# A change to a kernel

A Trainium2 kernel in raw Bass. Each change is traced through the code before it is run; then its result is given, and at the end why.

## The inputs

From the reference program:

~~~python
D_MODEL = 1024
BATCH = 1
SEQ = 512
DEPTH = 1
HEAD_DIM = 64
RET_HEADS = 8
DSA_HEADS = 8
RET_WIDTH = RET_HEADS * HEAD_DIM
DSA_WIDTH = DSA_HEADS * HEAD_DIM
MIX_WIDTH = RET_WIDTH + DSA_WIDTH
IDX_HEADS = 8
IDX_DIM = 64
TOPK_MAX = 256
RET_CHUNK = 128
Q_BLOCK = 128
D_FF = 2816
CONV_WIDTH = 3
ROPE_THETA = 10000.0
EPS = 1e-6
IN_SIZES = (RET_WIDTH, RET_WIDTH, RET_WIDTH, RET_WIDTH,
            DSA_WIDTH, HEAD_DIM, HEAD_DIM,
            IDX_HEADS * IDX_DIM, IDX_DIM, IDX_HEADS)
IN_WIDTH = 4 * RET_WIDTH + DSA_WIDTH + 2 * HEAD_DIM + IDX_HEADS * IDX_DIM + IDX_DIM + IDX_HEADS
DEPTH_2 = 2
N_A_LAYERS = DEPTH_2 // 2
N_B_LAYERS = DEPTH_2 - N_A_LAYERS
HGRN_EXPAND = 128
HGRN_HEADS = D_MODEL // HGRN_EXPAND
HGRN_DK = HGRN_EXPAND
HGRN_DV = D_MODEL // HGRN_HEADS
HGRN_D_KEY = HGRN_HEADS * HGRN_DK
HGRN_D_VAL = HGRN_HEADS * HGRN_DV
HGRN_CHUNK = 64
NSA_HEADS = 16
NSA_KV_HEADS = 4
NSA_GROUP = NSA_HEADS // NSA_KV_HEADS
N_BRANCH = 3
CMP_BLOCK = 32
def setup_inputs(seed=0):
    out = dict(first_inputs(seed))
    for name, value in second_inputs(seed + 1).items():
        if name != "x":
            out[name + "_2"] = value
    return out
def setup_inputs(seed=0):
    import zlib
    import numpy as np
    out = dict(_drawn_inputs(seed))
    spreads = {}
    factors = {'mix_norm_post': 3.308,
     'ffn_norm_pre': 3.174,
     'ffn_norm_post': 4.669,
     'conv_b': 6.691,
     'ada_b_2': 3.399,
     'norm_mix_2': 8.0,
     'norm_ffn_2': 8.0,
     'hgrn_out_norm_2': 8.0,
     'kv_ada_b_2': 8.0,
     'kv_norm_2': 27.059,
     'nsa_k_norm_2': 25.988,
     'cmp_pos_2': 30.129,
     'nsa_q_norm_2': 27.963}
    for name, (base, spread) in spreads.items():
        noise = np.random.default_rng([zlib.crc32(name.encode()), seed]).standard_normal(out[name].shape)
        drawn = base * np.exp(spread * noise) if base else spread * noise
        out[name] = __import__('jax').numpy.asarray(drawn.astype(out[name].dtype))
    for name, factor in factors.items():
        out[name] = (out[name] * factor).astype(out[name].dtype)
    return out
~~~

## The kernel

This version passes the check below. Parts that the changes do not touch are left out, as marked.

~~~python
from contextlib import ExitStack
import numpy as np
import concourse.bass as bass
from concourse import mybir
F32 = mybir.dt.float32
F32R = mybir.dt.float32r
I8 = mybir.dt.int8
ALU = mybir.AluOpType
ACT = mybir.ActivationFunctionType
AX = mybir.AxisListType.X
P = 128
S = 512
NT = S // P
D = 1024
KT = D // P
HD = 64
RH = 8
TOPK = 128
# ... lines 19 to 31 left out
HALF = 512
MAP = 16512
PIECE = 1024
ROWS_IN = 16 * 16
VEC_ROWS = [("mix_norm_pre", 8), ("ffn_norm_pre", 8), ("norm_mix_2", 16), ("norm_ffn_2", 16), ("kv_norm_2", 8), ("c_2", 8)]
def shape_constants():
# ... lines 38 to 59 left out
    return {"c_small": small.astype(f), "c_decay": decay.astype(f).reshape(P, RH * S),
            "c_masks": np.stack(masks, 1).astype(f)}
def build(nc, io, out):
    ctx = ExitStack()
    with ctx:
# ... lines 65 to 70 left out
        arena = sb("arena", [P, 28160])
# ... lines 72 to 78 left out
        w0_hi = over("w0_hi", [P, 2, PIECE], KT * S + 21824)
        w0_lo = over("w0_lo", [P, 2, PIECE], KT * S + 21824 + 2 * PIECE)
# ... lines 81 to 86 left out
        ada_acc = sb("ada_acc", [P, 2, HALF])
# ... lines 88 to 95 left out
        stat = sb("stat", [P, 256])
        fac = sb("fac", [P, 96])
        small2 = sb("small2", [P, 1040])
        junk = sb("junk", [P, D])
        junk2 = junk[:, HALF:D]
# ... lines 101 to 109 left out
        def carve(sizes):
            at, got = 0, []
            for n in sizes:
                got.append(arena[:, at:at + n])
                at += n
            assert at <= 28160, at
            return got
# ... lines 117 to 119 left out
        names = """consts_in x_in rows_in out_norm_in cmp_pos_in row_in out_done c_act_done ones_done norm_rms xn_ready
            x_ready mod_ready rope_done decayed ret_pv rel_used picked ret_square ret_rms mixed_ready p_ready
# ... lines 122 to 128 left out
        def plan_bank(key, bank=None, counted=True):
            if bank is None:
                bank = turn[0]
                turn[0] = (bank + 1) % 8
            assert key not in bank_use, key
            bank_use[key] = (bank, bank_fills[bank], bank_frees[bank])
            bank_fills[bank] += counted
            bank_frees[bank] += 1
        FULL, FREE = bank_full, bank_free
        def open_bank(key):
            b, _, free = bank_use[key]
            if free > 0:
                nc.tensor.wait_ge(FREE[b], free)
            return ps[:, b]
        def filled(eng, key):
            b, fill, _ = bank_use[key]
            eng.wait_ge(FULL[b], fill + 1)
            return ps[:, b]
        def full(key):
            return FULL[bank_use[key][0]]
        def free(key):
            return FREE[bank_use[key][0]]
        def evacuated(eng, key):
            b, _, f = bank_use[key]
            eng.wait_ge(FREE[b], f + 1)
        def own_order(eng, own):
# ... lines 155 to 158 left out
            def after(but=0):
                if count[0] > but:
                    eng.wait_ge(own, count[0] - but)
            return step, after
# ... lines 163 to 169 left out
        def arrived(eng, key, halves=(0, 1)):
            slot, counts = unit_at[key]
            for h in halves:
                eng.wait_ge(landed[2 * slot + h], counts[h])
            return ring[:, slot]
# ... lines 175 to 178 left out
            def half(h):
                return (lambda sl: in_halves(sl, 4, width)[:, h, :, at:at + n],
                        w[h * HALF:(h + 1) * HALF, c0:c0 + n].rearrange("(k p) n -> p k n", p=P))
            return [half(0)], [half(1)]
        def together(*loads):
            return [sum((load[h] for load in loads), []) for h in range(2)]
        down_groups = [(0, 4), (4, 4), (8, 4), (12, 4), (16, 4), (20, 2)]
# ... lines 186 to 193 stand in the diff
                plan_bank(("xT", i, kt))
        def plan_tok_gemm(name, pieces_of, n_units):
            for u in range(n_units):
                for t in range(NT):
                    plan_bank((name, u, t))
                unit((name, u), pieces_of(u), ("bank", (name, u, NT - 1)))
        ADA_W = [io["ada_w_2"][m] for m in range(4)] + [io["kv_ada_w_2"]]
# ... lines 201 to 228 left out
        def plan_ffn(i, w_up, w_down):
            for u in range(FFN_UNITS):
                for j in range(4):
                    plan_bank(("up", i, u, j))
# ... lines 233 to 238 left out
                for m, j in ada_after.get((i, u - 1), []):
                    plan_bank(("ada", m, j))
            for m, j in ada_after.get((i, FFN_UNITS - 1), []):
                plan_bank(("ada", m, j))
            for j in range(8):
                plan_bank(("down", i, j))
# ... lines 245 to 253 left out
            for mj in ada_down.get(i, []):
                plan_bank(("ada",) + mj)
        def plan_out(name, w, n_in=KT):
            for kt in range(n_in):
                plan_bank((name, "T", kt))
            for u in range(2):
                for t in range(NT):
                    plan_bank((name, u, t))
                plan_split_unit((name, u), columns(w, u * 512, 512), (name, u, NT - 1))
        def plan_attention(name, n_units, okeys):
            for i in range(n_units + 3):
                if i < n_units:
                    plan_bank((name, "S", i), i % 2)
                if 2 <= i < n_units + 2:
                    plan_bank((name, "T", i - 2), 2 + i % 2)
                if i >= 3 and (i - 3) % 8 < 2:
                    g, odd = (i - 3) // 8, (i - 3) % 8
                    plan_bank((name, "O", g, odd), 4 + 2 * (g % 2) + odd, counted=False)
        plan_norm(0)
        P1_PIECES = [(k, q) for k in range(len(P1_ORDER)) for q in range(4)]
        for k, name in enumerate(P1_ORDER):
            loads, at = [], 0
            total = sum(n for _, n in P1[name])
            for c0, n in P1[name]:
                loads.append(columns(w_in, c0, n, at, total))
                at += n
            for t in range(NT):
                plan_bank((name, t), 4 * (k % 2) + t)
# ... lines 282 to 295 stand in the diff
            if h < RH:
                for m in range(NT):
                    plan_bank(("ret_s", h, m), m)
            if h == 1:
                for t in range(NT):
                    plan_bank(("ret_o", t), 4 + t)
        DSA_UNITS = [(t, h) for t in range(NT) for h in range(RH)]
# ... lines 303 to 311 left out
        for key in H_UNITS:
            name, u = key
            for j in range(4):
                plan_bank((name, u, j))
# ... lines 316 to 319 left out
        for h in range(HH + 1):
            if h < HH:
                for lv in range(LEVELS + 1):
                    plan_bank(("diag", h, lv), lv % 4)
                for b in range(2):
                    plan_bank(("far", h, b), 4 + b)
            if h >= 1:
                plan_bank(("ho", h - 1), 6 + h % 2)
# ... lines 328 to 332 left out
        for j in range(4):
            plan_bank(("kvc", j))
# ... lines 335 to 338 left out
        for kv in range(2):
            for j in range(2):
                plan_bank(("cmp1", kv, j))
# ... lines 342 to 344 left out
        plan_bank("cmp2")
        plan_bank("cmpT")
        for t in range(NT):
            for j in range(5):
                plan_bank(("nT", t, j))
        GROUPS = [(t, kp) for t in range(NT) for kp in range(2)]
        for i in range(len(GROUPS) + 2):
            if i < len(GROUPS):
                plan_bank(("cS", i), i % 4)
            if 1 <= i <= len(GROUPS):
                plan_bank(("cT", i - 1), 4 + i % 2)
            if i >= 2:
                plan_bank(("cO", i - 2), 6 + i % 2)
        NSA_GROUPS = [(t, kp, br) for t in range(NT) for kp in range(2) for br in range(2)]
        plan_attention("nsa", 8 * len(NSA_GROUPS), None)
        for m, j in ADA_LATE:
            plan_bank(("ada", m, j))
            ada_unit(m, j)
# ... lines 363 to 370 stand in the diff
              "kk": a_kk.rearrange("p (q k n) -> p q k n", q=2, k=2)}
        rk_pair = [T1["rk"], tiles4(a_xn[:, 0:2048])]
        rv_tok, rg_tok = tiles4(a_rv), tiles4(a_rg)
        av_tok = a_av.rearrange("p (k n) -> p k n", k=5)
# ... lines 375 to 381 stand in the diff
        y1 = arena[:, 4096:8192].rearrange("p (k n) -> p k n", k=4)
        f_xn, f_hid, f_tmp = carve([4096, FT * S, 8 * S])
        hid = f_hid.rearrange("p (k n) -> p k n", k=FT)
        ftmp = f_tmp.rearrange("p (j n) -> p j n", j=8)
        hid_hi = x_hi[:, 0:4, :]
        hid_lo = x_hi[:, 4:8, :]
        yf = tiles4(f_xn)
        (h_v, h_sg, h_q, h_k, h_g, h_d0, h_at) = carve([4096, 4096, 4096, 4096, 4096, 3584, 4096])
# ... lines 390 to 396 left out
        k1 = small2[:, 0:512].rearrange("p (s n) -> p s n", s=4)
        q1 = small2[:, 512:1024].rearrange("p (s n) -> p s n", s=4)
        tot = small2[:, 1024:1032]
        y2 = tiles4(h_q)
        (n_xn, n_raw, n_qn, n_qr, n_k, n_v, n_hkv, n_vc) = carve([4096, 6144, 4096, 4096, 2048, 2048, 4096, 1024])
# ... lines 402 to 409 left out
        h1 = small2[:, 0:496].rearrange("p (kv n h i) -> p kv n h i", kv=2, n=2, h=4)
        kc_raw = small2[0:NCMP, 496:752]
        kc_tok = small2[0:NCMP, 752:1008].rearrange("p (h d) -> p h d", h=4)
        kc_t = small2[:, 0:256].rearrange("p (c q i) -> p c q i", c=2, q=2)
# ... lines 414 to 434 left out
        NORM_OUT = {
# ... lines 436 to 451 left out
        def dsa_unit(i):
            t, h = DSA_UNITS[i]
            n = (t + 1) * P
            return dict(q=T1["aq"][:, h // 2, t * P:(t + 1) * P], k=T1["kk"][:, h % 2, 0, 0:n], n=n,
                        bias=strip[:, 3 * P:] if t == 0 else sel_bias[t - 1],
                        v=lambda b: a_av[:, b * HD:b * HD + P], slot=h)
# ... lines 458 to 466 left out
        neg_max = stat[:, 160:164]
# ... lines 468 to 484 left out
        def _(sp):
            sp.wait_ge(s["x_in"], 16)
            for n, (pieces, _) in enumerate(units):
# ... lines 488 to 497 left out
        def _(pool):
# ... lines 499 to 501 left out
            g.memset(a_kk, 0.0).then_inc(s["zero_done"], 1)
# ... lines 503 to 509 left out
            def add_to_x(stage, y, keys=None):
                for t in (0, 1):
# ... lines 512 to 517 left out
                    g.tensor_tensor(x_tok[:, t], x_tok[:, t], y[:, t], ALU.add).then_inc(s["x_ready"], 1)
            filled(pool, ("rg", NT - 1))
            g.memset(a_xn[:, 0:2048], 0.0).then_inc(s["zero_done"], 1)
# ... lines 521 to 583 left out
            for i in range(len(NSA_GROUPS)):
# ... lines 585 to 590 left out
                g.tensor_tensor(w, w, n_tmp[:, i % 2], ALU.add).then_inc(s["nsa_added"], 1)
# ... lines 592 to 595 left out
        def _(act):
            a = nc.scalar
            step, after = own_order(act, s["act_step"])
# ... lines 599 to 625 left out
            def norm(i):
# ... lines 627 to 633 left out
                a.activation(stat[:, 4:8], stat[:, 0:4], ACT.Sqrt, scale=1.0 / D, bias=eps[:, :]).then_inc(s["norm_rms"], 1)
# ... lines 635 to 637 left out
            def norm_out(i):
                if i in MIXER_NORM:
                    if i:
                        act.wait_ge(s["mod_ready"], MOD_READY[NORM_MOD[i]])
                    _, gain, shift = NORM_OUT[i][0]
# ... lines 643 to 649 left out
                if i in FFN_NORM:
                    if i >= 2:
                        act.wait_ge(s["mod_ready"], MOD_READY[NORM_MOD[i]])
                    _, gain, shift = NORM_OUT[i][0]
# ... lines 654 to 670 left out
            def post_rms(i, y, keys):
                for t in range(NT):
                    for _, tt, key in keys:
                        if tt == t:
                            evacuated(act, key)
                    step(a.activation(junk[:, 0:1024], y[:, t], ACT.Square, accum_out=stat[:, 16 + t:17 + t]))
                    after()
                a.activation(stat[:, 20:24], stat[:, 16:20], ACT.Sqrt, scale=1.0 / D, bias=eps[:, :]).then_inc(s["y_rms"], 1)
            def high(key, src, to=w_hi):
                if key in highs:
                    return
                highs.add(key)
# ... lines 683 to 686 left out
            def out_parts(n, name):
                for kind, i in OUT_STEPS:
# ... lines 689 to 691 left out
                    else:
                        w = arrived(act, (name, i // 4), ((i % 4) // 2,))
# ... lines 694 to 719 left out
            def ffn(i):
                for u in range(FFN_UNITS):
                    w = arrived(act, ("up", i, u), (0,))
                    for q in range(4):
                        if q == 2:
                            arrived(act, ("up", i, u), (1,))
# ... lines 726 to 731 left out
                for g, (k0, n) in enumerate(down_groups):
                    w = arrived(act, ("down", i, g), (0,))
                    for k in range(k0, k0 + n):
                        if k == k0 + n // 2:
                            arrived(act, ("down", i, g), (1,))
# ... lines 737 to 759 left out
            def pt_out(eng, e, name, i):
                unit_of, _, (_, _, PT), base = ATT[name]
# ... lines 762 to 770 left out
            def p1_out(k, t):
                name = P1_ORDER[k]
                if name == "rv" or name == "rg":
                    p = filled(act, (name, t))
                    dst, f = (rv_tok, ACT.Copy) if name == "rv" else (rg_tok, ACT.Silu)
                    a.activation(dst[:, t], p, f).then_inc(free((name, t)), 1)
                    return
                p = filled(act, (name, "T", t))
                if name == "kk":
                    act.wait_ge(s["zero_done"], 2)
                    for q in range(2):
                        d = slice(64 * q, 64 * q + 64)
                        ins = a.activation(T1["kk"][d, q, :, t * P:(t + 1) * P],
                                           p[d, 0:2 * P].rearrange("p (k n) -> p k n", k=2), ACT.Copy)
                    ins.then_inc(free((name, "T", t)), 1)
# ... lines 786 to 811 stand in the diff
                    o = [0, 512, 896, 1152][m]
                    if h >= 2 and m == 0:
                        act.wait_ge(s["ret_pv"], h - 1)
                    p = filled(act, ("ret_s", h, m))
                    a.activation(sT[:, h % 2, o:o + n], p[:, 0:n], ACT.Copy).then_inc(free(("ret_s", h, m)), 1)
            for t in range(NT):
# ... lines 818 to 824 stand in the diff
            out_parts(0, "mix1")
            post_rms(0, y1, tok_keys("mix1"))
            norm(1)
            ffn(0)
            post_rms(1, yf, down_keys(0))
            norm(2)
            def h_result(key, k):
# ... lines 832 to 846 left out
                elif k == 2:
                    after()
                    step(a.activation(fe, fa, ACT.Exp, scale=-1.0))
                elif k == 3:
                    after()
# ... lines 852 to 856 left out
            for g, (key, k) in enumerate(H_PIECES):
                w = arrived(act, key, (k // 4,))
# ... lines 859 to 863 left out
            def ho_squares(h):
                evacuated(act, ("ho", h))
                after()
                for t in range(NT):
                    step(a.activation(junk[:, t * P:(t + 1) * P], v_tok[:, t, h * P:(h + 1) * P], ACT.Square,
                                      accum_out=stat[:, 96 + 8 * t + h:97 + 8 * t + h]))
# ... lines 870 to 897 left out
            after()
            a.activation(stat[:, 128:160], stat[:, 96:128], ACT.Sqrt, scale=1.0 / P, bias=eps[:, :]).then_inc(s["ho_rms"], 1)
# ... lines 900 to 920 left out
            a.activation(stat[:, 128:224], stat[:, 32:128], ACT.Sqrt, scale=1.0 / HD, bias=eps[:, :]).then_inc(s["raw_rms"], 1)
# ... lines 922 to 927 left out
            a.activation(stat[0:NCMP, 248:252], stat[0:NCMP, 244:248], ACT.Sqrt, scale=1.0 / HD, bias=eps[0:NCMP, :]).then_inc(s["cmp_rms"], 1)
# ... lines 929 to 959 left out
        def _(dve):
            v = nc.vector
            step, after = own_order(dve, s["dve_step"])
# ... lines 963 to 965 left out
            def norm(i):
# ... lines 967 to 969 left out
                for t in range(NT):
                    v.tensor_scalar(XN[i][:, t], x_tok[:, t], stat[:, 8 + t:9 + t], None, ALU.mult).then_inc(s["xn_ready"], 1)
                for key, slot, at, n in EARLY.get(i, []):
                    low(key, arrived(dve, slot, (0,))[:, at:at + n], *((w2_lo, w2_hi) if i == 2 else (w_lo, w_hi)))
                if i in MIXER_NORM:
                    if i == 0:
                        filled(dve, ("xT", 0, KT - 1))
                    for kt in range(KT):
                        evacuated(dve, ("xT", i, kt))
                        v.tensor_copy(x_hi[:, kt], ada_acc[:, kt % 2]).then_inc(s["x0_hi"], 1)
# ... lines 980 to 1003 left out
            def post_norm(stage, i, y, keys):
# ... lines 1005 to 1014 left out
                for t in (2, 3):
                    dve.wait_ge(s["y_scaled"], NT * stage + t + 1)
                    v.tensor_tensor(x_tok[:, t], x_tok[:, t], y[:, t], ALU.add).then_inc(s["x_ready_v"], 1)
            def post_gate(stage, m, y, keys):
# ... lines 1019 to 1023 left out
                for t in (2, 3):
# ... lines 1025 to 1027 left out
                    v.tensor_tensor(x_tok[:, t], x_tok[:, t], y[:, t], ALU.add).then_inc(s["x_ready_v"], 1)
# ... lines 1029 to 1060 left out
            def ada_out(m, j):
                p = filled(dve, ("ada", m, j))
                if j >= 4:
                    dve.wait_ge(s[f"gate_row_in{m % 2}"], 16 * (m // 2 + 1))
                    r = row[:, m % 2, (j - 4) * HALF:(j - 3) * HALF]
                    v.tensor_tensor(r, p, r, ALU.add).then_inc(free(("ada", m, j)), 1)
# ... lines 1067 to 1072 left out
                v.tensor_reduce(raw_col, prod, AX, ALU.add).then_inc(free(("ada", m, j)), 1)
                evacuated(dve, ("ada", m, j))
                dst = mod[:, m, 1, 4 * j:4 * j + 4] if j < 2 else raw_col
                step(v.tensor_tensor(dst, raw_col, vec[:, BIAS + 24 * m + 4 * j:BIAS + 24 * m + 4 * j + 4], ALU.add))
                after()
                if j >= 2:
                    ins = v.scalar_tensor_tensor(mod[:, m, 0, 4 * (j - 2):4 * (j - 1)], raw_col, 1.0,
                                                 MOD_GAIN[m][:, 4 * (j - 2):4 * (j - 1)], ALU.add, ALU.mult)
# ... lines 1081 to 1084 left out
            def low(key, src, to=w_lo, hi=w_hi):
                if key in lows:
                    return
                lows.add(key)
                n = split_at[key]
                dve.wait_ge(s["hi_done"], n + 1)
                width, depth = src.shape[-1], to.shape[1]
                v.tensor_tensor(to[:, n % depth, 0:width], src, hi[:, n % depth, 0:width].bitcast(F32), ALU.subtract).then_inc(s["lo_done"], 1)
# ... lines 1093 to 1095 left out
            def up_taps(i, u, tiles):
                for q in tiles:
# ... lines 1098 to 1103 left out
                    step(v.scalar_tensor_tensor(buf[:, 1:S], p[:, 0:S - 1], vec[:, CONV + 44 + n:CONV + 45 + n],
                                                buf[:, 1:S], ALU.mult, ALU.add))
                    after()
                    v.scalar_tensor_tensor(buf[:, 2:S], p[:, 0:S - 2], vec[:, CONV + n:CONV + 1 + n],
                                           buf[:, 2:S], ALU.mult, ALU.add).then_inc(free(("up", i, u, q)), 1)
# ... lines 1109 to 1119 left out
            def ffn(i):
                for u in range(FFN_UNITS):
                    w = arrived(dve, ("up", i, u), (0,))
                    for q in range(4):
                        if q == 2:
                            arrived(dve, ("up", i, u), (1,))
                        low(("up", i, u, q), w[:, q * PIECE:(q + 1) * PIECE])
# ... lines 1127 to 1138 left out
                for g, (k0, n) in enumerate(down_groups):
                    w = arrived(dve, ("down", i, g), (0,))
                    for k in range(k0, k0 + n):
                        if k == k0 + n // 2:
                            arrived(dve, ("down", i, g), (1,))
                        low(("down", i, k), in_halves(w, n // 2, PIECE)[:, (k - k0) // (n // 2), (k - k0) % (n // 2)])
# ... lines 1145 to 1149 left out
            def rope(src, t, a, b, heads, read=None):
# ... lines 1151 to 1162 left out
                after()
            def raw_squares(t, h0):
                w = raw[:, t, h0:h0 + 8, :]
                sq = junk[:, 0:HALF].rearrange("p (h d) -> p h d", h=8)
                step(v.tensor_tensor(sq, w, w, ALU.mult))
                after()
                v.tensor_reduce(stat[:, 32 + 24 * t + h0:40 + 24 * t + h0], sq, AX, ALU.add).then_inc(s["raw_done"], 1)
# ... lines 1170 to 1172 left out
            def attention(name, bias_ready, finish):
                unit_of, n_units, (L, PB, PT), base = ATT[name]
                for i in range(n_units + 4):
                    if i < n_units:
# ... lines 1177 to 1181 left out
                        v.tensor_tensor_reduce(L[:, i % 2, 0:u["n"]], p[:, 0:u["n"]], u["bias"], -SCALE, 3e38,
                                               ALU.add, ALU.min, neg_max[:, i % 4:i % 4 + 1]).then_inc(free((name, "S", i)), 1)
# ... lines 1184 to 1190 left out
                    if i >= 4 and (i - 4) % 8 == 7:
                        finish((i - 4) // 8, base)
            v.memset(eps[:, :], EPS).then_inc(s["e_done"], 1)
            p = filled(dve, "vec")
            v.tensor_copy(vec[:, :], p[:, 0:416]).then_inc(free("vec"), 1)
            norm(0)
            dve.wait_ge(s["consts_in"], 32)
# ... lines 1198 to 1204 stand in the diff
                a, b, o = rope_a[:, n % 2], rope_b[:, n % 2], rope_o[:, n % 2]
                if name == "kk":
                    step(v.tensor_copy(av_tok[:, t], p[:, 64:128]))
                    step(v.tensor_scalar(iw[:, t], p[:, 192:200], (RH * HD) ** -0.5, None, ALU.mult))
                    for j, c in enumerate((0, 128)):
                        rope(p[:, c:c + 64], t, a[:, 64 * j:64 * j + 64], b[:, 64 * j:64 * j + 64], 1, (name, t) if j else None)
                    av = a[:, 0:128].rearrange("p (j d) -> p j d", j=2).unsqueeze(2)
                    bv = b[:, 0:128].rearrange("p (j d) -> p j d", j=2).unsqueeze(2)
                    v.tensor_tensor(o[:, 0:256].rearrange("p (j q d) -> p j q d", j=2, q=2), bcast(av, [P, 2, 2, HD]),
                                    bcast(bv, [P, 2, 2, HD]), ALU.add).then_inc(s["rope_done"], 1)
# ... lines 1215 to 1254 stand in the diff
            after()
            for t in range(NT):
                p = filled(dve, ("ret_o", t))
                v.tensor_tensor(mixed[:, t, 0:512].rearrange("p (h d) -> p h d", h=RH), p.rearrange("p (h d) -> p h d", h=RH),
                                bcast(stat[:, 96 + 8 * t:104 + 8 * t].unsqueeze(2), [P, RH, HD]), ALU.mult)\
                    .then_inc(free(("ret_o", t)), 1)
            def dsa_bias(i):
                if i % RH == 0 and i // RH >= 1:
                    dve.wait_ge(s["picked"], i // RH)
            def dsa_finish(g, base):
# ... lines 1265 to 1267 left out
                after()
# ... lines 1269 to 1291 left out
            for g, (key, k) in enumerate(H_PIECES):
                w = arrived(dve, key, (k // 4,))
                low((key, k), w[:, k * S:(k + 1) * S], w2_lo, w2_hi)
                if g >= H_LAG and H_PIECES[g - H_LAG][0][0] == "hf" and H_PIECES[g - H_LAG][1] >= 4:
                    (_, u), j = H_PIECES[g - H_LAG]
# ... lines 1297 to 1299 left out
                    v.tensor_tensor_scan(HG[:, h], keep, HG[:, h], 0.0, ALU.mult, ALU.add).then_inc(s["g_done"], 1)
# ... lines 1301 to 1312 left out
            for h in range(HH + 1):
                if h < HH:
# ... lines 1315 to 1318 left out
                    v.tensor_tensor(tot[:, 0:1], G[:, 0, P - 1:P], G[:, 1, P - 1:P], ALU.add).then_inc(s["tabs_done"], 1)
# ... lines 1320 to 1344 left out
            step(v.reciprocal(stat[:, 160:192], stat[:, 128:160]))
            after()
            dve.wait_ge(s["sg_done"], 8)
            for t in range(NT):
                w = v_tok[:, t].rearrange("p (h d) -> p h d", h=HH)
                v.tensor_tensor(w, w, bcast(stat[:, 160 + 8 * t:168 + 8 * t].unsqueeze(2), [P, HH, P]), ALU.mult).then_inc(s["ho_scaled"], 1)
# ... lines 1351 to 1361 left out
            for j in range(4):
                p = filled(dve, ("kvc", j))
                for q in range(2):
                    for par in range(2):
# ... lines 1366 to 1369 left out
                        ins = v.tensor_tensor(win[d, j // 2, :, 2 * (j % 2) + q, :], src, bcast(pos, [64, 16, NCMP]), ALU.add)
# ... lines 1371 to 1403 left out
            v.tensor_reduce(stat[0:NCMP, 244:248], kc_tok, AX, ALU.add).then_inc(s["cmp_sq"], 1)
# ... lines 1405 to 1437 left out
            for i in range(3 * NT):
# ... lines 1439 to 1444 left out
                v.tensor_tensor(n_o[:, i % 2], n_b[:, i % 2], n_o[:, i % 2], ALU.add).then_inc(s["rope2_done"], 1)
            for i in range(len(GROUPS) + 2):
                if i < len(GROUPS):
# ... lines 1448 to 1452 left out
                    v.tensor_tensor(L.rearrange("p (q g) c -> p g q c", q=2), p.rearrange("p (g q c) -> p g q c", g=4, q=2)[:, :, :, 0:NCMP],
                                    bcast(cmp_bias[:, t].unsqueeze(1).unsqueeze(1), [P, 4, 2, NCMP]), ALU.add).then_inc(free(("cS", i)), 1)
# ... lines 1455 to 1510 left out
        def _(pe):
            mm = nc.tensor.matmul
# ... lines 1513 to 1521 left out
            tr(b[:, 304:416], bias_rows, ident[0:112, 0:112]).then_inc(full("vec"), 1)
            def turn(src, key):
# ... lines 1524 to 1526 left out
                ins.then_inc(full(key), 1)
# ... lines 1528 to 1535 left out
            def tok_bank(w, h, t, key, n):
# ... lines 1537 to 1539 left out
                ins.then_inc(full(key), 1)
            def tok_gemm(name, h, n_units, width=lambda u: 512):
                for u in range(n_units):
                    n = width(u)
                    w = in_halves(arrived(pe, (name, u)), 4, n)
                    for t in range(NT):
                        tok_bank(w, h, t, (name, u, t), n)
            def feat_gemm(ukey, h, keys):
                w = arrived(pe, ukey)[:, 0:KT * 512].rearrange("p (k n) -> p k n", k=KT)
                for j, key in enumerate(keys):
                    b = open_bank(key)
                    for k in range(KT):
                        ins = mm(b, w[:, k, j * P:(j + 1) * P], h[:, k, :], start=(k == 0), stop=(k == KT - 1))
                    ins.then_inc(full(key), 1)
            def split_piece(key, q, bank_keys, bs, n, xl=x_lo, wh=w_hi, wl=w_lo):
# ... lines 1555 to 1557 left out
                for t in range(NT):
                    c = slice(t * P, (t + 1) * P)
                    if q == 0:
                        bs[t] = open_bank(bank_keys[t])
                    for k in range(2):
                        b = bs[t][:, 0:n]
                        mm(b, x_hi[:, 2 * q + k, c], hi[:, k], start=((q, k) == (0, 0)), stop=False)
                        mm(b, x_hi[:, 2 * q + k, c], lo[:, k], start=False, stop=False)
                        ins = mm(b, xl[:, 2 * q + k, c], hi[:, k], start=False, stop=((q, k) == (3, 1)))
                    if q == 3:
                        ins.then_inc(full(bank_keys[t]), 1)
                if q < 3:
                    ins.then_inc(s["piece_done"], 1)
            def ada_row(m, j):
                pe.wait_ge(s["acc_done"], ADA_N[(m, j)] + 1)
                pe.wait_ge(s["ones_done"], 1)
                b = open_bank(("ada", m, j))
                mm(b, ones[:, :], ada_acc[:, ADA_N[(m, j)] % 2], start=True, stop=True).then_inc(full(("ada", m, j)), 1)
            def ffn(i):
                for u in range(FFN_UNITS):
                    keys = [("up", i, u, j) for j in range(4)]
                    bs = [None] * 4
                    for q in range(4):
# ... lines 1581 to 1585 left out
                        for j in range(4):
                            if q == 0:
                                bs[j] = open_bank(keys[j])
                            c = slice(j * P, (j + 1) * P)
                            for k in range(2):
                                first, last = (q, k) == (0, 0), (q, k) == (3, 1)
                                mm(bs[j], wh[:, k, c], x_hi[:, 2 * q + k], start=first, stop=False)
                                mm(bs[j], wh[:, k, c], x_lo[:, 2 * q + k], start=False, stop=False)
                                ins = mm(bs[j], wl[:, k, c], x_hi[:, 2 * q + k], start=False, stop=last)
                            if q == 3 and j < 3:
                                ins.then_inc(full(keys[j]), 1)
                        if q < 3:
                            ins.then_inc(s["piece_done"], 1)
                    ins.then_inc(full(keys[3]), 1)
# ... lines 1600 to 1603 left out
                bs = [open_bank(("down", i, j)) for j in range(8)]
                for k in range(FT):
# ... lines 1606 to 1608 left out
                    for t in range(NT):
                        c = slice(t * P, (t + 1) * P)
                        for half in range(2):
                            f = slice(half * HALF, (half + 1) * HALF)
                            b = bs[2 * t + half]
                            mm(b, hid_hi[:, k % 4, c], w_hi[:, n % 2, f], start=(k == 0), stop=False)
                            mm(b, hid_hi[:, k % 4, c], w_lo[:, n % 2, f], start=False, stop=False)
                            ins = mm(b, hid_lo[:, k % 4, c], w_hi[:, n % 2, f], start=False, stop=(k == FT - 1))
                            if k == FT - 1:
                                ins.then_inc(full(("down", i, 2 * t + half)), 1)
# ... lines 1619 to 1622 left out
            def attention(name, ready):
                unit_of, n_units, (L, PB, PT), base = ATT[name]
                for i in range(n_units + 3):
                    if i < n_units:
                        u = unit_of(i)
                        b = open_bank((name, "S", i))
                        mm(b[:, 0:u["n"]], u["q"], u["k"], start=True, stop=True).then_inc(full((name, "S", i)), 1)
                    if 2 <= i < n_units + 2:
                        u = unit_of(i - 2)
                        pe.wait_ge(s["p_ready"], base + i - 1)
                        b = open_bank((name, "T", i - 2))
                        for c in range(u["n"] // P):
                            ins = tr(b[:, c * P:(c + 1) * P], PB[:, i % 2, c * P:(c + 1) * P], ident)
                        ins.then_inc(full((name, "T", i - 2)), 1)
                    if i >= 3:
# ... lines 1638 to 1640 left out
                        b = open_bank(okey) if j % 8 < 2 else ps[:, bank_use[okey][0]]
# ... lines 1642 to 1644 left out
                        for c in range(nb):
                            ins = mm(b[:, slot * P:(slot + 1) * P], PT[:, j % 2, c * P:(c + 1) * P], u["v"](c),
# ... lines 1647 to 1659 left out
            norm(0)
            for k, q in P1_PIECES:
                name = P1_ORDER[k]
                if k == 0:
                    pe.wait_ge(s["x0_split"], 2 * q + 2)
                if q == 0:
                    bs = [None] * NT
# ... lines 1667 to 1689 stand in the diff
                    evacuated(pe, (nm, "T", tt))
            for tt in range(NT):
                evacuated(pe, ("rv", tt))
            for h in range(RH + 1):
                if h < RH:
                    for m in range(NT):
                        b = open_bank(("ret_s", h, m))
                        mm(b[:, 0:S - m * P], rk_pair[h % 2][:, h // 2, m * P:(m + 1) * P], T1["rq"][:, h // 2, m * P:S],
                           start=True, stop=True).then_inc(full(("ret_s", h, m)), 1)
                if h >= 1:
                    g = h - 1
                    if h == 1:
                        obs = [open_bank(("ret_o", t)) for t in range(NT)]
                    pe.wait_ge(s["decayed"], h)
                    for t in range(NT):
                        for m in range(t + 1):
                            o = [0, 512, 896, 1152][m] + (t - m) * P
                            ins = mm(obs[t][:, g * HD:(g + 1) * HD], sT[:, g % 2, o:o + P], rv_tok[:, m, g * HD:(g + 1) * HD],
                                     start=(m == 0), stop=(m == t))
                        if h == RH:
                            ins.then_inc(full(("ret_o", t)), 1)
                    if h < RH:
# ... lines 1712 to 1722 left out
            for key, k in H_PIECES:
# ... lines 1724 to 1730 left out
                for j in range(4):
                    if k == 0:
                        bs[j] = open_bank((name, u, j))
                    c = slice(j * P, (j + 1) * P)
                    for w, x, first, last in ((hi, x_hi, True, False), (lo, x_hi, False, False), (hi, x2_lo, False, True)):
                        start, stop = first and k == 0, last and k == KT - 1
                        if name in ("hq", "hf"):
                            ins = mm(bs[j], w[:, c], x[:, k], start=start, stop=stop)
                        else:
                            ins = mm(bs[j], x[:, k, c], w, start=start, stop=stop)
                    if k == KT - 1:
                        ins.then_inc(full((name, u, j)), 1)
# ... lines 1743 to 1747 left out
            for h in range(HH + 1):
                if h < HH:
                    L = lvl[h % 2]
                    for lv in range(LEVELS + 1):
                        b = open_bank(("diag", h, lv))
# ... lines 1753 to 1756 left out
                        for t in range(NT):
                            c = slice(t * P, (t + 1) * P)
                            k, q = (HK[:, h, c], HQ[:, h, c]) if lv == 0 else (L[:, lv - 1, c], L[:, lv - 1, c])
                            ins = mm(b[:, c], k, q, start=True, stop=True)
                        ins.then_inc(full(("diag", h, lv)), 1)
                    pe.wait_ge(s["q1_done"], 4 * (h + 1))
                    b = open_bank(("far", h, 0))
                    mm(b[:, 0:P], k1[:, 0], q1[:, 0], start=True, stop=True)
                    mm(b[:, P:3 * P], k1[:, 3], q1[:, 1:3].rearrange("p s n -> p (s n)"), start=True, stop=True).then_inc(full(("far", h, 0)), 1)
                    b = open_bank(("far", h, 1))
                    mm(b[:, 0:2 * P], k1[:, 1], q1[:, 1:3].rearrange("p s n -> p (s n)"), start=True, stop=True)
                    mm(b[:, 2 * P:3 * P], k1[:, 2], q1[:, 3], start=True, stop=True).then_inc(full(("far", h, 1)), 1)
                if h >= 1:
                    g = h - 1
                    b = open_bank(("ho", g))
# ... lines 1772 to 1774 left out
                    for t in range(NT):
                        for m in range(t + 1):
                            ins = mm(b[:, t * P:(t + 1) * P], attn[:, g % 2, m, t * P:(t + 1) * P], v_tok[:, m, g * P:(g + 1) * P],
                                     start=(m == 0), stop=(m == t))
                    ins.then_inc(full(("ho", g)), 1)
# ... lines 1780 to 1789 left out
            for kv in range(2):
                w = arrived(pe, ("cmp1", kv)).rearrange("p (r n) -> p r n", r=16)
                for n in range(2):
                    b = open_bank(("cmp1", kv, n))
                    for r in range(16):
                        ins = mm(b[:, 0:4 * NCMP], w[:, r, n * P:(n + 1) * P], win[:, kv, r].rearrange("p h i -> p (h i)"),
                                 start=(r == 0), stop=(r == 15))
                    ins.then_inc(full(("cmp1", kv, n)), 1)
# ... lines 1798 to 1801 left out
            b = open_bank("cmp2")
            for kv in range(2):
                for kh in range(NSA_KV):
                    for n in range(2):
                        ins = mm(b[0:NCMP, kv * 256 + kh * HD:kv * 256 + (kh + 1) * HD], h1[:, kv, n, kh], w2_sb[:, kv, n, :],
                                 start=(n == 0), stop=(n == 1))
            ins.then_inc(full("cmp2"), 1)
            pe.wait_ge(s["cmp_tok"], 1)
            b = open_bank("cmpT")
            for c in range(2):
                ins = tr(b[:, 32 * c:32 * c + NCMP], kc_tok[:, 2 * c:2 * c + 2, :].rearrange("p h d -> p (h d)"), ident[0:NCMP, 0:NCMP])
            ins.then_inc(full("cmpT"), 1)
            for t in range(NT):
                for j in range(3):
                    i = 3 * t + j
                    if j < 2:
# ... lines 1818 to 1821 left out
                        ins.then_inc(full(("nT", t, j)), 1)
# ... lines 1823 to 1827 left out
                    ins.then_inc(full(key), 1)
# ... lines 1829 to 1832 left out
            for i in range(len(GROUPS) + 2):
                if i < len(GROUPS):
# ... lines 1835 to 1839 left out
                    ins.then_inc(full(("cS", i)), 1)
                if 1 <= i <= len(GROUPS):
# ... lines 1842 to 1846 left out
                    ins.then_inc(full(("cT", i - 1)), 1)
                if i >= 2:
# ... lines 1849 to 1854 left out
                    ins.then_inc(full(("cO", i - 2)), 1)
# ... lines 1856 to 1879 left out
~~~

## The check

Each version is built for the chip and then run in the instruction-level simulator with its race detector on. The run must end, and the outputs must be finite and agree with the reference within bounds. A version can fail by a data race, a semaphore race, a deadlock, NaN or inf, wrong values, a read of memory that it has not written, or a refusal by the build. The simulator fills memory that was never written with NaN and refuses most reads of bytes that still belong to an earlier tile.

## Change 1, to the kernel above

~~~diff
--- before.py
+++ after.py
@@ -186,8 +186,9 @@
         w_in, w_out = io["w_in"][0], io["w_out"][0]
         P1 = {"iq": [(2688, 512)], "kk": [(2560, 128), (3200, 72)], "aq": [(2048, 512)], "rk": [(512, 512)],
               "rq": [(0, 512)], "rv": [(1024, 512)], "rg": [(1536, 512)]}
-        P1_ORDER = ["iq", "kk", "aq", "rk", "rq", "rv", "rg"]
-        ROPED = ["iq", "kk", "aq", "rk", "rq"]
+        P1_ORDER = ["iq", "kk", "rv", "rk", "rq", "aq", "rg"]
+        ROPED = ["iq", "kk", "rk", "rq", "aq"]
+        INDEX_UNIT = P1_ORDER.index("rk")
         plan_bank("vec")
         def plan_norm(i):
             for kt in range(KT):
@@ -282,14 +283,15 @@
             if k and P1_ORDER[k - 1] in ROPED:
                 for t in range(NT):
                     plan_bank((P1_ORDER[k - 1], "T", t), 4 * ((k - 1) % 2) + t)
+            if k == INDEX_UNIT:
+                for t in range(1, NT):
+                    for h in range(RH):
+                        plan_bank(("index", t, h), h % 4)
             plan_split_unit(name, together(*loads), (name, NT - 1))
         def p1_piece(w, k, q):
             n = sum(c for _, c in P1[P1_ORDER[k]])
             at = (q // 2) * (SLOT // 2) + (q % 2) * 2 * n
             return w[:, at:at + 2 * n]
-        for t in range(1, NT):
-            for h in range(RH):
-                plan_bank(("index", t, h))
         unit("decay", [[(lambda sl, h=h: sl[:, h * 2048:(h + 1) * 2048], io["c_decay"][:, h * 2048:(h + 1) * 2048])] for h in range(2)],
              ("sem", "decayed", RH))
         for h in range(RH + 1):
@@ -363,8 +365,8 @@
         plan_out("mix3", io["nsa_w_out_2"][0])
         plan_norm(5)
         plan_ffn(2, io["ffn_w_in_2"][1], io["ffn_w_out_2"][1])
-        (a_xn, a_rq, a_rk, a_aq, a_iq, a_kk, a_rv, a_rg, a_av, a_tmp, a_sT, a_isc, a_sel, a_rel) = carve(
-            [4096, 2048, 2048, 2048, 2048, 2048, 2048, 2048, 320, 3072, 2560, 1152, 1152, 1024])
+        (a_xn, a_rq, a_rk, a_aq, a_iq, a_kk, a_rv, a_rg, a_av, a_tmp, a_sT, a_sel, a_rel) = carve(
+            [4096, 2048, 2048, 2048, 2048, 2048, 2048, 2048, 320, 3072, 2560, 1152, 1024])
         tiles4 = lambda a: a.rearrange("p (k n) -> p k n", k=4)
         xn = tiles4(a_xn)
         T1 = {"rq": tiles4(a_rq), "rk": tiles4(a_rk), "aq": tiles4(a_aq), "iq": tiles4(a_iq),
@@ -375,7 +377,8 @@
         iw = fac[:, 64:96].rearrange("p (t h) -> p t h", t=NT)
         rope_a, rope_b, rope_o = [a_tmp[:, i * 1024:(i + 1) * 1024].rearrange("p (j n) -> p j n", j=2) for i in range(3)]
         sT = a_sT.rearrange("p (j n) -> p j n", j=2)
-        isc, sel_bias = [[a[:, o:o + n] for o, n in ((0, 256), (256, 384), (640, 512))] for a in (a_isc, a_sel)]
+        isc = [small2[:, 0:256], junk[:, 0:384], junk[:, 384:896]]
+        sel_bias = [a_sel[:, o:o + n] for o, n in ((0, 256), (256, 384), (640, 512))]
         rel = a_rel.rearrange("p (j n) -> p j n", j=2)
         mixed = tiles4(a_xn)
         att_l, att_p, att_pt = rope_a, rope_b, rope_o
@@ -786,26 +789,31 @@
                     return
                 a.activation(T1[name][:, :, t * P:(t + 1) * P], p.rearrange("p (k n) -> p k n", k=4), ACT.Copy)\
                     .then_inc(free((name, "T", t)), 1)
+            def index_relu(t):
+                n = (t + 1) * P
+                for h in range(RH):
+                    i = RH * (t - 1) + h
+                    p = filled(act, ("index", t, h))
+                    if i >= 2:
+                        act.wait_ge(s["rel_used"], i - 1)
+                    a.activation(rel[:, i % 2, 0:n], p[:, 0:n], ACT.Relu).then_inc(free(("index", t, h)), 1)
             for g, (k, q) in enumerate(P1_PIECES):
                 w = arrived(act, P1_ORDER[k], (q // 2,))
                 high((P1_ORDER[k], q), p1_piece(w, k, q), w0_hi)
-                if g >= 5:
+                if g >= 5 and P1_ORDER[P1_PIECES[g - 5][0]] != "rv":
                     p1_out(P1_PIECES[g - 5][0], P1_PIECES[g - 5][1])
+                if k == INDEX_UNIT:
+                    if q == 0:
+                        for t in range(NT):
+                            p1_out(k - 1, t)
+                    else:
+                        index_relu(q)
             for k, t in P1_PIECES[-5:]:
                 p1_out(k, t)
             act.wait_ge(s["zero_done"], 3)
             for t in range(NT):
                 evacuated(act, ("rk", "T", t))
             a.activation(rk_pair[1][64:128], rk_pair[0][64:128], ACT.Copy).then_inc(s["rk_shifted"], 1)
-            i = 0
-            for t in range(1, NT):
-                n = (t + 1) * P
-                for h in range(RH):
-                    p = filled(act, ("index", t, h))
-                    if i >= 2:
-                        act.wait_ge(s["rel_used"], i - 1)
-                    a.activation(rel[:, i % 2, 0:n], p[:, 0:n], ACT.Relu).then_inc(free(("index", t, h)), 1)
-                    i += 1
             for h in range(RH):
                 for m in range(NT):
                     n = S - m * P
@@ -818,7 +826,7 @@
                 p = filled(act, ("ret_o", t))
                 if t >= 1:
                     act.wait_ge(s["ret_rms"], t)
-                a.activation(junk[:, 0:512], p, ACT.Square).then_inc(s["ret_square"], 1)
+                a.activation(ada_acc[:, 0], p, ACT.Square).then_inc(s["ret_square"], 1)
             act.wait_ge(s["ret_rms"], NT)
             a.activation(stat[:, 64:96], stat[:, 32:64], ACT.Sqrt, scale=1.0 / HD, bias=eps[:, :]).then_inc(s["ret_square"], 1)
             attention("dsa", None)
@@ -1198,7 +1206,8 @@
             step(v.tensor_copy(masks[:, :, :], mask_rows))
             dve.wait_ge(s["c_act_done"], 1)
             def roped(k, t):
-                name, n = P1_ORDER[k], NT * k + t
+                name = P1_ORDER[k]
+                n = NT * ROPED.index(name) + t
                 p = filled(dve, (name, t))
                 if n >= 2:
                     filled(dve, (ROPED[(n - 2) // NT], "T", (n - 2) % NT))
@@ -1215,40 +1224,53 @@
                 else:
                     rope(p, t, a, b, 8, (name, t))
                     v.tensor_tensor(o, a, b, ALU.add).then_inc(s["rope_done"], 1)
-            for k, q in P1_PIECES:
-                w = arrived(dve, P1_ORDER[k], (q // 2,))
-                low((P1_ORDER[k], q), p1_piece(w, k, q), w0_lo, w0_hi)
-                if k and P1_ORDER[k - 1] in ROPED:
-                    roped(k - 1, q)
-            i = 0
-            for t in range(1, NT):
+            def index_sum(t):
                 n = (t + 1) * P
                 w = isc[t - 1]
                 for h in range(RH):
+                    i = RH * (t - 1) + h
                     evacuated(dve, ("index", t, h))
                     if h:
                         dve.wait_ge(s["rel_used"], i)
                         v.scalar_tensor_tensor(w, rel[:, i % 2, 0:n], iw[:, t, h:h + 1], w, ALU.mult, ALU.add).then_inc(s["rel_used"], 1)
                     else:
                         v.tensor_scalar(w, rel[:, i % 2, 0:n], iw[:, t, h:h + 1], None, ALU.mult).then_inc(s["rel_used"], 1)
-                    i += 1
-                dve.wait_ge(s["rel_used"], i)
+                dve.wait_ge(s["rel_used"], RH * t)
                 step(v.tensor_tensor(w[:, t * P:n], w[:, t * P:n], strip[:, 3 * P:], ALU.add))
-                after()
-            for r in range(TOPK // 8):
+            def pick_max():
                 for t in range(1, NT):
                     after(2)
                     step(v.max(best[:, t - 1], isc[t - 1]))
+            def pick_replace():
                 for t in range(1, NT):
                     after(2)
                     step(v.match_replace(isc[t - 1], best[:, t - 1], isc[t - 1], REPLACED))
+            for k, q in P1_PIECES:
+                w = arrived(dve, P1_ORDER[k], (q // 2,))
+                low((P1_ORDER[k], q), p1_piece(w, k, q), w0_lo, w0_hi)
+                if k and P1_ORDER[k - 1] in ROPED:
+                    roped(k - 1, q)
+                if k == INDEX_UNIT and q:
+                    index_sum(q)
+                if k > INDEX_UNIT:
+                    if q == 0:
+                        after()
+                    if q % 2 == 0:
+                        pick_max()
+                    else:
+                        pick_replace()
+            EARLY_ROUNDS = 2 * (len(P1_ORDER) - 1 - INDEX_UNIT)
+            for r in range(EARLY_ROUNDS, TOPK // 8):
+                pick_max()
+                pick_replace()
+            filled(dve, ("rg", NT - 1))
             after()
             for t in range(1, NT):
                 w = isc[t - 1]
                 v.tensor_scalar(sel_bias[t - 1], w, REPLACED / 2, NEG, ALU.is_ge, ALU.mult).then_inc(s["picked"], 1)
             for t in range(NT):
                 dve.wait_ge(s["ret_square"], t + 1)
-                v.tensor_reduce(stat[:, 32 + 8 * t:40 + 8 * t], junk[:, 0:512].rearrange("p (h d) -> p h d", h=RH), AX, ALU.add)\
+                v.tensor_reduce(stat[:, 32 + 8 * t:40 + 8 * t], ada_acc[:, 0].rearrange("p (h d) -> p h d", h=RH), AX, ALU.add)\
                     .then_inc(s["ret_rms"], 1)
             dve.wait_ge(s["ret_square"], NT + 1)
             step(v.reciprocal(stat[:, 96:128], stat[:, 64:96]))
@@ -1667,23 +1689,24 @@
                 split_piece(name, q, [(name, t) for t in range(NT)], bs, sum(c for _, c in P1[name]), x0_lo, w0_hi, w0_lo)
                 if k and P1_ORDER[k - 1] in ROPED:
                     before = P1_ORDER[k - 1]
-                    i = NT * (k - 1) + q
+                    i = NT * ROPED.index(before) + q
                     pe.wait_ge(s["rope_done"], i + 1)
                     b = open_bank((before, "T", q))
                     nb = 2 if before == "kk" else 4
                     for c in range(nb):
                         ins = tr(b[:, c * P:(c + 1) * P], rope_o[:, i % 2, c * P:(c + 1) * P], ident)
                     ins.then_inc(full((before, "T", q)), 1)
-            for t in range(1, NT):
-                for h in range(RH):
-                    if h == 0 and t == 1:
+                if k == INDEX_UNIT and q < NT - 1:
+                    t = q + 1
+                    if t == 1:
                         pe.wait_ge(s["zero_done"], 2)
                         for nm in ("iq", "kk"):
                             for tt in range(NT):
                                 evacuated(pe, (nm, "T", tt))
-                    b = open_bank(("index", t, h))
-                    mm(b[:, 0:(t + 1) * P], T1["iq"][:, h // 2, t * P:(t + 1) * P], T1["kk"][:, h % 2, 1, 0:(t + 1) * P],
-                       start=True, stop=True).then_inc(full(("index", t, h)), 1)
+                    for h in range(RH):
+                        b = open_bank(("index", t, h))
+                        mm(b[:, 0:(t + 1) * P], T1["iq"][:, h // 2, t * P:(t + 1) * P], T1["kk"][:, h % 2, 1, 0:(t + 1) * P],
+                           start=True, stop=True).then_inc(full(("index", t, h)), 1)
             pe.wait_ge(s["zero_done"], 4)
             for nm in ("rk", "rq", "aq"):
                 for tt in range(NT):
~~~

### Trace

1. The diff, hunk by hunk.
 - Order: `P1_ORDER` becomes iq 0, kk 1, rv 2, rk 3, rq 4, aq 5, rg 6. `ROPED` becomes iq, kk, rk, rq, aq, and `INDEX_UNIT` is 3.
 - Plan: the 24 "index" banks move inside unit 3 and are pinned to `h % 4`.
 - Carve: `a_isc` (1152 columns) goes, so `a_sel` and `a_rel` move down.
 - `isc` moves to `small2[:, 0:256]`, `junk[:, 0:384]` and `junk[:, 384:896]`.
 - ACT: `index_relu` runs inside unit 3, the rv evacuation is batched at q = 0, and the ret square goes to `ada_acc[:, 0]`.
 - DVE: `roped` is numbered by `ROPED`, `index_sum` runs in unit 3, and top-k rounds run in units 4 to 6. The ret reduce reads `ada_acc`.
 - PE: the rope index follows `ROPED`, and the index matmuls run in unit 3 for q = 0..2.

2. Banks. Do pinned banks 0-3 collide with a neighbour? Unit 2 (rv) uses 0-3 and kk's transposes use 4-7. Unit 3 (rk) uses 4-7 and has no transposes, because rv is not roped. The index takes 0-3 six times per bank, then rq takes 0-3. PE opens them in the planned order: rk at q = 0, index t = 1, 2, 3 at q = 0, 1, 2, then rq at k = 4, q = 0. The old 24 calls advanced `turn` by 24, which is 0 mod 8, so later unpinned plans keep their banks. The bank plan holds.

3. Is any ACT piece lost or repeated? At g = 12 `p1_out` takes piece 7 (kk, 3), then rv 0..3. At g = 13, 14, 15, 16 the delayed pieces 8 to 11 are all rv and are skipped. At g = 17 piece 12 (rk, 0) is taken. The tail covers 23 to 27 (aq 3 and rg 0..3). Each tile is evacuated once.

4. Can unit 3 deadlock? After split piece 12, PE opens index(1, 0..3), which needs rv freed; ACT does that at g = 12. Index(1, 4) needs `index_relu(1)`, which follows `high` for piece 13. With two slots that should need only piece 11, although the wait inside `high` is left out. At i = 2 ACT waits `rel_used >= 1`, which DVE supplies in `index_sum(1)` after `low` of piece 13. That `low` needs `hi_done` 14, already given by ACT. PE then leaves q = 0. The same pattern serves t = 2 and t = 3. No cycle shows in the printed lines.

5. Rope counts. For rk, t = 0, `n = 4*2 + 0 = 8`, and the reuse guard is `ROPED[6//4]` = kk, T 2, the last reader of `rope_o[0]`. PE waits `rope_done >= 9`; eight come from iq and kk and the ninth from rk 0. The last, aq 3, has n = 19 and waits for 20. These agree.

6. Top-k rounds. In each of units 4, 5 and 6, q = 0 and 2 run `pick_max`, and q = 1 and 3 run `pick_replace`. That is two rounds per unit and six in all. `EARLY_ROUNDS = 2 * (7 - 1 - 3) = 6`, and `range(6, 16)` does the other ten. `after(2)` before the first replace covers max t = 1, since two younger maxes follow it. Rope steps in between only tighten this. The opening `after()` at k = 4 covers the last strip add.

7. Arena offsets, which the removed carve entry moves. Summing columns up to `a_tmp`: 4096 + 7*2048 + 320 + 3072 = 21824.
 - Before: sT 21824-24384, isc 24384-25536, sel 25536-26688, rel 26688-27712.
 - After: sT 21824-24384, sel 24384-25536, rel 25536-26560.
 The total falls, so space is no concern.

8. Where do `w0_hi` and `w0_lo` lie? They are placed at `KT * S + 21824` and 2048 columns later. The body of `over` is left out. The offset 21824 is exactly the end of `a_tmp`, so `KT * S` reads as a 4096-column buffer in front of the arena. That gives `w0_hi` arena columns 21824-23872 and `w0_lo` 23872-25920. Measured from the arena's own start, `w0_lo` would end at 30016, past 28160. With the first base the old rel at 26688 lay clear of w0, while sT, isc and part of sel lay under it. Those were touched only after the projections.

9. Does the moved rel touch live w0 bytes? `rel[:, 0]` is 25536-26048. `w0_lo` slot 1 is 24896-25920. They share 25536-25920, which is slot 1 columns 640-1023. rk has n = 512, so its pieces are 1024 columns wide and fill the slot.

10. Timing at g = 13, assuming pieces are numbered from 0 here. ACT issues `high` for piece 13, then `a.activation(rel[:, i % 2, 0:n], ...)` with i = 0, n = 256, writing 25536-25792. That write waits only for index(1, 0) to be filled, which PE does after piece 12. DVE meanwhile runs `low` for piece 13, writing all of `w0_lo[:, 1]` after `hi_done >= 14`. Nothing makes ACT's first relu wait for that `low`, and nothing makes `low` wait for the relu. Two engines write the same bytes unordered.

11. Could other waits cover it later? The relu at i = 2 waits for `rel_used >= 1`, which does follow `low` of 13. It then writes the same columns before PE reads piece 13, because PE issues split piece 13 only after all of index t = 1. The low weights would then be rectified scores. If the piece parity were the other way, piece 14 would meet rel in the same unit. Should `over` start at the arena itself, `w0_hi` at 25920-27968 would cover `rel[:, 1]` at 26048-26560, again live. Both bases tried give an overlap.

12. Remaining places. `isc` in small2 and junk avoids w0. sel_bias (24384-25536) lies under `w0_lo`, but it is written only after `filled(dve, ("rg", NT - 1))`, when PE has finished reading w0. sT is also written after P1. In `ada_acc[:, 0]`, each Square waits for the previous `ret_rms` and each reduce waits for `ret_square`. The operands are SBUF or PSUM on ACT and DVE, both legal.

13. Weighing. Banks, counts and ordering of the new pipeline close. The fault is the shift of `a_rel` by 1152 columns onto the staging buffer of the low weight parts, while both are now live in unit 3. The unordered ACT and DVE writes come first and do not depend on values. Wrong values would follow from the same overlap. The uncertainty is the hidden body of `over`. The forecast is a data race.

Verdict before the run: it fails with a data race (chance of passing: 9 in 100).

### Result

The version failed with a data race.

~~~text
RaceCondition: Single-core race (core 0)
WRITE(arena) without proper synchronization with prior op WRITE(w0_lo_55) which is DVE instruction #90, but this WRITE is only synchronized with DVE instructions through #89.
Prior Instruction I-4189 : DVE TensorTensor wait:S[hi_done]>=14 out=[dt.float32r@w0_lo_55_set+1024:[[2048, 128], [1, 1024]]] in=[dt.float32@ring_set+5120:[[8192, 128], [1, 1024]], dt.float32@w0_hi_54_set+1024:[[2048, 128], [1, 1024]]] op=AluOpType.subtract  update:S[lo_done]++1
Current Instruction I-1101 : ACT Activation wait:S[bank_full0]>=6 out=[dt.float32@arena_set+25536:[[28160, 128], [1, 256]]] in=[dt.float32@ps_set:[[4096, 128], [1, 256]], 0, 1, 0] func=ActivationFunctionType.Relu  update:S[bank_free0]++1
~~~

## Trying a fix

Steps 9, 10: ACT's Relu writes arena 25536-25792 inside w0_lo slot 1, columns 24896-25920, while DVE's subtract #90 fills it. Reserving 1152 columns before a_sel restores rel to 26688, beyond the staging; a_sel also returns, making this safer than a new gap.

~~~diff
--- before.py
+++ after.py
@@ -366,6 +366,6 @@
         plan_norm(5)
         plan_ffn(2, io["ffn_w_in_2"][1], io["ffn_w_out_2"][1])
-        (a_xn, a_rq, a_rk, a_aq, a_iq, a_kk, a_rv, a_rg, a_av, a_tmp, a_sT, a_sel, a_rel) = carve(
-            [4096, 2048, 2048, 2048, 2048, 2048, 2048, 2048, 320, 3072, 2560, 1152, 1024])
+        (a_xn, a_rq, a_rk, a_aq, a_iq, a_kk, a_rv, a_rg, a_av, a_tmp, a_sT, a_gap, a_sel, a_rel) = carve(
+            [4096, 2048, 2048, 2048, 2048, 2048, 2048, 2048, 320, 3072, 2560, 1152, 1152, 1024])
         tiles4 = lambda a: a.rearrange("p (k n) -> p k n", k=4)
         xn = tiles4(a_xn)
~~~

The carve ends at 27712, within 28160, and both rel halves lie past 25920, where w0_lo ends. The early index pipeline stays, with isc in small2 and junk. The new risk is a second fault hidden behind the first: an unprinted user of junk, small2, ada_acc or the arena tail during the projections. The printed waits and counts close, so a pass is more likely than not. Chance of passing: 77 in 100.

The patched version passed the check.

The run confirms that the overlap is gone and that no second fault showed in the check; the patched version was not run on a chip. The patch cures the fault by address, adds no wait, and keeps the early index pipeline. It gives up the 1152 columns that the change had freed. That `w0_lo` ends at 25920 rests on the left-out body of `over`. The entry `a_gap` is the only hunk, so this run tested it alone.

## Why change 1 failed

The rule is the message's: two engines may not write the same bytes unordered. The architecture page of the Trainium skill calls unsynced concurrent access to the same memory a real hazard. Before the change `a_rel` lay clear of the staging buffers, and the index relus came after the projections.

A chip would be harmed too (not run): the relu at i = 2, ordered after `low` by `rel_used`, overwrites low weights before PE reads piece 13.

The trace in hindsight. The forecast of a data race was right. Steps 7 to 10 decided it: the carve sums, the extent of slot 1, and a relu with no wait on the `low` of piece 13.

Step 8 guessed the base of `over`; the reported pair fits its first reading. Step 4 rested on the left-out wait inside `high`; the patched version, with the same schedule, ran to its end, so the deadlock doubt closes for the check. Step 11's later overwrite follows from the printed lines and that first reading, but the run stopped at the race before it could show.

To carry over. When an entry is dropped from a carved arena, recompute the offset of every later entry against buffers laid over that arena at fixed offsets. Do this above all when the same change moves uses of a shifted entry into the time when such a buffer is live.
